# A change to a kernel

A Trainium2 kernel in raw Bass. Each change is traced through the code before it is run; then its result is given, and at the end why.

## The inputs

From the reference program:

~~~python
D_MODEL = 2048
BATCH = 1
SEQ = 256
DEPTH = 1
N_META = 16
GRID_W = 64
ROW_WIN = 8
COL_WIN = 16
NA_HEAD_DIM = 64
NA_WIDTH = D_MODEL // 2
NA_HEADS = NA_WIDTH // NA_HEAD_DIM
SSM_WIDTH = D_MODEL // 2
SSM_GROUP = 16
SSM_GROUPS = SSM_WIDTH // SSM_GROUP
SSM_STATE = 64
DT_MIN = 1e-3
DT_MAX = 1e-1
D_FF = ((8 * D_MODEL // 3 + 255) // 256) * 256
CONV_W = 3
RMS_EPS = 1e-6
IN_SPLITS = [NA_WIDTH, 2 * NA_WIDTH, 3 * NA_WIDTH, 3 * NA_WIDTH + SSM_WIDTH,
             3 * NA_WIDTH + SSM_WIDTH + D_MODEL]
IN_COLS = 3 * NA_WIDTH + SSM_WIDTH + 2 * D_MODEL
kernel_name = "hybrid_natten_s5_convffn_encoder"
_drawn_inputs = setup_inputs
def setup_inputs(seed: int = 0) -> dict:
    key = jax.random.key(seed)
    ks = jax.random.split(key, 24)
    f32 = jnp.float32
    G, N, C = SSM_GROUPS, SSM_STATE, SSM_GROUP
    def nrm(k, shape, scale):
        return jax.random.normal(k, shape, f32) * scale
    n_idx = jnp.arange(N, dtype=f32)
    lam_re = -0.5 + 0.01 * jax.random.normal(ks[5], (DEPTH, 2, G, N), f32)
    lam_im = math.pi * n_idx + 0.01 * jax.random.normal(ks[6], (DEPTH, 2, G, N), f32)
    log_step = jax.random.uniform(ks[7], (DEPTH, 2, G), f32, math.log(DT_MIN), math.log(DT_MAX))
    b_scale = (2.0 * C) ** -0.5
    c_scale = (2.0 * N) ** -0.5
    return {
        "x": nrm(ks[0], (BATCH, SEQ, D_MODEL), 1.0),
        "meta_tokens": nrm(ks[1], (N_META, D_MODEL), 1.0),
        "norm1_g": 1.0 + nrm(ks[2], (DEPTH, D_MODEL), 0.02),
        "w_in": nrm(ks[3], (DEPTH, D_MODEL, IN_COLS), D_MODEL ** -0.5),
        "na_rpb": nrm(ks[4], (DEPTH, NA_HEADS, 2 * ROW_WIN - 1, 2 * COL_WIN - 1), 0.02),
        "ssm_lam_re": lam_re,
        "ssm_lam_im": lam_im,
        "ssm_log_step": log_step,
        "ssm_b_re": nrm(ks[8], (DEPTH, 2, G, N, C), b_scale),
        "ssm_b_im": nrm(ks[9], (DEPTH, 2, G, N, C), b_scale),
        "ssm_c_re": nrm(ks[10], (DEPTH, 2, G, C, N), c_scale),
        "ssm_c_im": nrm(ks[11], (DEPTH, 2, G, C, N), c_scale),
        "ssm_d": nrm(ks[12], (DEPTH, SSM_WIDTH), 1.0),
        "w_glu": nrm(ks[13], (DEPTH, SSM_WIDTH, SSM_WIDTH), SSM_WIDTH ** -0.5),
        "w_proj_na": nrm(ks[14], (DEPTH, NA_WIDTH, D_MODEL), NA_WIDTH ** -0.5),
        "w_proj_ssm": nrm(ks[15], (DEPTH, SSM_WIDTH, D_MODEL), SSM_WIDTH ** -0.5),
        "w_out": nrm(ks[16], (DEPTH, D_MODEL, D_MODEL), D_MODEL ** -0.5),
        "norm2_g": 1.0 + nrm(ks[17], (DEPTH, D_MODEL), 0.02),
        "w_up": nrm(ks[18], (DEPTH, D_MODEL, 2 * D_FF), D_MODEL ** -0.5),
        "conv_w": nrm(ks[19], (DEPTH, CONV_W, D_FF), CONV_W ** -0.5),
        "conv_b": nrm(ks[20], (DEPTH, D_FF), 0.01),
        "w_down": nrm(ks[21], (DEPTH, D_FF, D_MODEL), D_FF ** -0.5),
        "final_g": 1.0 + nrm(ks[22], (D_MODEL,), 0.02),
    }
def setup_inputs(seed=0):
    import zlib
    import numpy as np
    out = dict(_drawn_inputs(seed))
    spreads = {}
    factors = {'norm1_g': 8.0,
     'na_rpb': 23.808,
     'ssm_lam_re': 64.0,
     'ssm_lam_im': 27.286,
     'ssm_log_step': 25.911,
     'ssm_b_re': 39.76,
     'ssm_b_im': 39.432,
     'ssm_c_re': 39.392,
     'ssm_c_im': 39.568,
     'norm2_g': 3.647,
     'conv_b': 23.946,
     'final_g': 7.971}
    for name, (base, spread) in spreads.items():
        noise = np.random.default_rng([zlib.crc32(name.encode()), seed]).standard_normal(out[name].shape)
        drawn = base * np.exp(spread * noise) if base else spread * noise
        out[name] = __import__('jax').numpy.asarray(drawn.astype(out[name].dtype))
    for name, factor in factors.items():
        out[name] = (out[name] * factor).astype(out[name].dtype)
    return out
~~~

## The kernel

This version passes the check below. Parts that the changes do not touch are left out, as marked.

~~~python
import math
from contextlib import ExitStack
import numpy as np
import concourse.bass as bass
from concourse import mybir
D_MODEL = 2048
SEQ = 256
N_META = 16
GRID_W = 64
ROW_WIN = 8
COL_WIN = 16
DH = 64
HEADS = (D_MODEL // 2) // DH
HALF = D_MODEL // 2
GROUP = 16
GROUPS = HALF // GROUP
STATE = 64
D_FF = ((8 * D_MODEL // 3 + 255) // 256) * 256
# ... lines 19 to 21 left out
DIRS = 2
P = 128
L = N_META + SEQ
LIVE = N_META - 2
NL = L - LIVE
KT = D_MODEL // P
KH = HALF // P
FT = D_FF // P
DEPTH = 4
UNIT = 1024
CB = 256
HB = 512
UKT = UNIT // CB
X_PARTS = ((0, 2), (2, 4), (4, 8), (8, 12), (12, 16))
# ... lines 36 to 38 left out
CHUNK = 4
NCH = L // CHUNK
PAIRS = GROUPS // 2
GSLOTS = 3
WSLOTS = 2
PB = P // (2 * GROUP)
TG = P // GROUP
# ... lines 46 to 53 left out
WK = N_META + GRID_ROWS * KCOLS
NB = WK - P
KB = P // 2
KA = WK - KB
KEYS_A = (slice(0, KA), slice(KB, WK))
TWO_PI_HI = 6.28125
TWO_PI_MID = 0.0019350051879882812
# ... lines 61 to 67 stand in the diff
    ACT = mybir.ActivationFunctionType
    ALU = mybir.AluOpType
    AX = mybir.AxisListType
    ds = bass.ds
    q_d = nc.dram_tensor("q_scratch", [KH, P, SEQ], F, kind="Internal").ap()
    k_d = nc.dram_tensor("k_scratch", [KH, P, 2 * WK], F, kind="Internal").ap()
# ... lines 74 to 79 stand in the diff
        def sem(name):
            return ctx.enter_context(nc.semaphore(name))
        base = (nc.sbuf_base + 31) // 32 * 32
        cursor = [base]
        def keep(name, shape, dt=F):
            t = nc.alloc_sbuf_tensor_at(name, shape, dt, offset=cursor[0])
            cursor[0] += (int(np.prod(shape[1:])) * 4 + 31) // 32 * 32
# ... lines 87 to 101 left out
        ident = keep("ident", [P, P])
# ... lines 103 to 109 left out
        sgm = keep("half_signs", [P, 2])
        eye = keep("same_channel", [P, 2, GROUP])
        arena = (cursor[0] + 31) // 32 * 32
        def at(name, off, shape, dt=F):
            assert off % 32 == 0 and arena + off + int(np.prod(shape[1:])) * 4 <= nc.sbuf_usable_end, (name, off)
            return nc.alloc_sbuf_tensor_at(name, shape, dt, offset=arena + off)
        X = at("scan_states", 0, [P, NCH // 2, DIRS * GROUPS, 2])
        prm = at("params", 0, [P, 24, P])
        pw = at("powers", 12288, [P, CHUNK + 1, 2, P])
# ... lines 119 to 128 left out
        U2 = at("u_chunks", o_y + 8704, [P, PAIRS, NCH])
        R1 = at("b_states", 52736, [P, DIRS * GROUPS, GROUP])
        C1 = at("c_states", 60928, [P, DIRS * GROUPS, GROUP])
        C2 = at("c_swapped", 69120, [P, DIRS * GROUPS, GROUP])
        pwG1 = at("pow_out", 77312, [P, DIRS * GROUPS, CHUNK])
        pwG2 = at("pow_out_im", 79360, [P, DIRS * GROUPS, CHUNK])
        aa = at("chunk_step", 81408, [P, 2, DIRS * GROUPS])
# ... lines 136 to 147 stand in the diff
        yl = at("y_loaded", o_y, [P, KH, CHUNK, NCH])
        yT = at("y_ssm", 87744, [P, KH, L])
        anh = at("attn_hi", 44032, [P, KH, NL], R)
        anl = at("attn_lo", 44032 + 8256, [P, KH, NL], R)
        strip = nc.alloc_sbuf_tensor_at("lag_strip", [P, 2, LAGS, GROUP], F, offset=o_sq)
        qm = nc.alloc_sbuf_tensor_at("q_meta", [P, KH, 2], F, offset=o_sq + 896)
        km = nc.alloc_sbuf_tensor_at("k_meta", [P, KH, N_META], F, offset=o_sq + 960)
# ... lines 155 to 160 left out
        S = at("scores", 80128, [P, 4, WK])
# ... lines 162 to 184 left out
        ps = ctx.enter_context(nc.psum_tensor("ps", [P, 8, 512], F))
# ... lines 186 to 191 left out
        s_tab = [sem(f"state_tables_loaded_{n}") for n in "bc"]
# ... lines 193 to 216 left out
        s_u = sem("u_chunks_ready")
        s_kev = sem("qkv_block_copied")
        s_kst = [sem(f"qk_stored_{i}") for i in range(2)]
        s_vtd = sem("v_block_copied")
        s_vtp = sem("v_transposed")
# ... lines 222 to 229 stand in the diff
        s_scan = sem("scan_done")
        s_gm = sem("g_made")
        s_kps = sem("strip_summed")
        s_st = sem("strip_masked")
        s_yps = sem("y_summed")
# ... lines 235 to 328 left out
        def bias_load(eng, b):
            if b > 1:
                eng.wait_ge(s_bm, b - 1)
            eng.dma_start(bi[:, b % 2, :, :], near_bias[b]).then_inc(s_bl[b % 2], 16)
        @block.sync
        def _(sp):
            def x_load(n):
                first, last = X_PARTS[n]
                sp.dma_start(x0T[:, first:last, :], tokens[:, first:last, :]).then_inc(s_x[n], 16)
            def load(base_u, k, src):
                if isinstance(base_u, int) and base_u + k < DEPTH:
                    pass
                else:
                    sp.wait_ge(s_lo, base_u + (k - DEPTH + 1))
# ... lines 343 to 345 left out
                sp.dma_start(dst, src).then_inc(s_raw[k % DEPTH], 16)
# ... lines 347 to 360 left out
            first_load(5)
            x_load(4)
            first_load(6)
            first_load(7)
            sp.dma_start(prm[:, 0:3, :], ssm_params).then_inc(s_par, 16)
# ... lines 366 to 372 stand in the diff
                else:
                    for h in range(2):
                        sp.dma_start(swapped[64 * h:64 * h + 64, gs, :], src[64 - 64 * h:128 - 64 * h, gs, :])\
                          .then_inc(s_tab[n], 16)
            for k in range(8):
                load_in(U_U, 3 * HALF, 1, (k,))
# ... lines 379 to 386 stand in the diff
                if k == 0:
                    sp.wait_ge(s_ust, 16 * 4)
# ... lines 389 to 396 stand in the diff
                if 8 <= u < 12:
                    table_load(1, u - 8)
            for i in range(ITERS_IN):
                load_in(U_Q, 0, i)
            def y_store(t):
                sp.wait_ge(s_yge, t + 1)
                sp.dma_start(y_d[t, :, :, :, :, :].rearrange("b g j c n -> (g j c) b n"),
                             U2[:, PB * t:PB * (t + 1), :]).then_inc(s_yst[t % 2], 16)
            def y_load(t):
                sp.wait_ge(s_yst[t % 2], 16 * (t // 2 + 1))
                for j in range(CHUNK):
                    sp.dma_start(yl[:, t, j, :], y_d[t, :, :, j, :, :].rearrange("b g c n -> (b g) c n")).then_inc(s_yl, 16)
            for i in range(4):
                load_in(U_G, 4 * HALF, i)
            for t in range(KH):
# ... lines 412 to 415 left out
                if t == 2:
                    for n in range(2):
                        sp.wait_ge(s_kst[n], 16 * 8)
                        sp.wait_ge(s_vst[n], 16 * 4)
                    sp.wait_ge(s_gm, KH // 2)
# ... lines 421 to 423 left out
                elif t == 5:
                    sp.wait_ge(s_gm, KH)
# ... lines 426 to 446 left out
            with sp.Fori(0, FT // 4) as i:
                for k in range(16):
                    col = i * (2 * CB) + ((k // 8) * CB + (k % 8 // 4) * D_FF)
                    load(U_UP + 16 * i, k, kblock(w_up[0], col, k % 4))
            for half in range(2):
                with sp.Fori(0, FT // 4) as i:
                    for k in range(4):
                        src = w_down[0][ds(i * (4 * P) + k * P, P), half * UNIT:(half + 1) * UNIT]
                        load((U_DOWN + FT * half) + 4 * i, k, src)
            for h in range(2):
                sp.wait_ge(s_oc[h], 1)
                sp.dma_start(out[0, 0:P, h * HALF:(h + 1) * HALF], otok[:, 0, h * HALF:(h + 1) * HALF]).then_inc(s_out, 16)
            for c in range(2):
                for h in range(2):
                    sp.wait_ge(s_oc[h], c + 2)
                    sp.dma_start(out[0, P:SEQ, cols_of(h, c)], otok[:, 1, cols_of(h, c)]).then_inc(s_out, 16)
            sp.wait_ge(s_out, 96)
        def hi_unit(act, base_u, k):
# ... lines 465 to 467 left out
            act.activation(slot(whi, k), slot(raw, k), ACT.Copy).then_inc(s_hi, 1)
        def lo_unit(pool, base_u, k):
            pool.wait_ge(s_hi, base_u + (k + 1))
            pool.tensor_tensor(slot(wlo, k), slot(raw, k), slot(whi, k).bitcast(F), ALU.subtract).then_inc(s_lo, 1)
# ... lines 472 to 476 left out
        def _(pool):
# ... lines 478 to 515 left out
            def bias_reach(b):
# ... lines 517 to 519 left out
                for ht in range(4):
                    last = pool.tensor_tensor(
# ... lines 522 to 541 left out
        def _(act):
# ... lines 543 to 554 left out
            def x_hi(n):
                act.wait_ge(s_x[n], 16)
                for k in range(*X_PARTS[n]):
                    act.activation(hnh[:, k, :], x0T[:, k, :], ACT.Copy, scale=gains[:, k:k + 1]).then_inc(s_nh, 1)
# ... lines 559 to 602 left out
            def v_copy(i, k):
# ... lines 604 to 610 left out
                act.activation(vm[:, 4 * i + 2 * k:4 * i + 2 * k + 2, :].rearrange("p a b -> p (a b)"),
                               ps[0:N_META, b, 0:CB], ACT.Copy, scale=tsp[0:N_META, 0:1]).then_inc(s_vcp, 1)
            def v_store(i, k):
                act.wait_ge(s_vcp, 2 * i + (k + 1 + SEED))
                col = i * (2 * CB) + k * CB
                act.dma_start(v_d[:, :, col:col + CB].rearrange("h p c -> p h c"), vst[k][0:KA, 0:2, :]).then_inc(s_vst[k], 16)
                act.dma_start(o_d[:, col:col + CB], vst[k][:, 2, :]).then_inc(s_vst[k], 16)
            def v_blocks(i):
                for k in range(2):
# ... lines 620 to 624 left out
                    for h in range(2):
                        last = act.activation(window(stg[:, k, :, :], h), window_source(2 * k, h), ACT.Copy)
                    last.then_inc(s_vtd, 1)
# ... lines 628 to 630 left out
                    elif i:
                        v_copy(i - 1, 1)
                        v_store(i - 1, 1)
            for i in range(ITERS_IN):
                v_blocks(i)
            v_copy(ITERS_IN - 1, 1)
            def store_block(n):
# ... lines 638 to 657 stand in the diff
            act.wait_ge(s_pd, 1)
            for t in range(KH):
# ... lines 660 to 667 stand in the diff
                    hi_unit(act, U_K + DEPTH, 2 * t + 3)
            def q_copy(n):
                act.wait_ge(s_used, U_Q + 4 * (n + 1))
                act.wait_ge(s_kst[n % 2], 32 * (n // 2 + 2))
                banks = 2 * ((n + 1) % 2)
# ... lines 673 to 675 left out
                act.activation(qm[:, 2 * n:2 * n + 2, :], ps[:, banks:banks + 2, 0:2], ACT.Copy).then_inc(s_qev, 1)
# ... lines 677 to 679 left out
            def gate_copy(n):
                act.wait_ge(s_used, U_G + 4 * (n + 1))
                banks = 2 * ((n + 1) % 2)
                act.activation(gate_na[:, 2 * n:2 * n + 2, :], ps[:, banks:banks + 2, 0:NL], ACT.Copy).then_inc(s_ga, 1)
# ... lines 684 to 694 left out
            for t in range(KH):
                hi_unit(act, U_G + 4 * G_SCAN + DEPTH, t)
                act.wait_ge(s_yps, t + 1)
                act.activation(U2[:, PB * t:PB * (t + 1), :], ps[:, 4:4 + PB, 0:NCH], ACT.Gelu_apprx_tanh).then_inc(s_yge, 1)
            def att_exp(b):
                act.wait_ge(s_nm, b + 1 + SEED)
                for ht in range(4):
                    last = act.activation(S[:, ht, :], S[:, ht, :], ACT.Exp,
                                          bias=stat[:, 0, ht:ht + 1], accum_out=stat[:, 1, ht:ht + 1])
                last.then_inc(s_e, 1)
            def att_hi(b):
                act.wait_ge(s_pv, b + 1 + SEED)
                for t in range(2):
                    last = act.activation(by_query(anh[:, b, 2:NL])[:, t, :, :],
                                          ps[:, t, 2 * WK:2 * WK + P].rearrange("p (r c) -> p r c", c=QCOLS), ACT.Copy)
                last.then_inc(s_ah, 1)
# ... lines 711 to 713 left out
            def y_order():
# ... lines 715 to 717 left out
                act.activation(ygh[:, :, :], yT[:, :, LIVE:L], ACT.Copy).then_inc(s_ygh, 1)
# ... lines 719 to 733 left out
            act.activation(ptm[:, :], ps[0:N_META, 2, 0:2 * HEADS], ACT.Copy).then_inc(s_m6, 1)
# ... lines 735 to 739 left out
            for q in range(2):
# ... lines 741 to 755 left out
                for m in range(4):
                    act.wait_ge(s_z, 4 * q + m + 1)
                    act.activation(zh[:, 4 * q + m, :], mt[:, m, :], ACT.Copy).then_inc(s_zh, 1)
# ... lines 759 to 849 left out
        def _(dve):
            for seeded in (s_nl, s_g, s_nm, s_al, s_mx, s_h1, s_fm, s_fl):
                dve.sem_inc(seeded, SEED)
            def lo(unit):
                lo_unit(dve, U_U, unit)
# ... lines 855 to 879 left out
            def gate_block(gate, f, two_banks):
                dve.tensor_tensor(gate[:, f:f + 2, :], two_banks,
                                  rstd[:, LIVE:L].unsqueeze(1).to_broadcast([P, 2, NL]), ALU.mult).then_inc(s_g, 1)
            def u_block(n):
                dve.wait_ge(s_used, U_U + max(4 * (n + 1), 7 + n))
                bank = U_BANKS[n]
                src = ps[:, bank:bank + 2, 0:L].rearrange("p k (c j) -> p k j c", j=CHUNK)
                by = rstd[:, :].rearrange("p (c j) -> p j c", j=CHUNK).unsqueeze(1).to_broadcast([P, 2, CHUNK, NCH])
                dve.tensor_tensor(un[:, 2 * n:2 * n + 2, :, :], src, by, ALU.mult).then_inc(s_u, 1)
            def k_block(n):
# ... lines 890 to 897 left out
                dve.tensor_tensor(km[:, 2 * n:2 * n + 2, :], ps[:, 0:2, 0:N_META],
                                  rstd[:, 0:N_META].unsqueeze(1).to_broadcast([P, 2, N_META]), ALU.mult).then_inc(s_kev, 1)
            def norm(which, n):
                dve.wait_ge(s_ss, which + 1)
                dve.tensor_scalar(rstd[:, 0:n], ps[:, 6, 0:n], 1.0 / D_MODEL, EPS, ALU.mult, ALU.add).then_inc(s_var, 1)
# ... lines 903 to 906 left out
            def mul(o, a, b):
                dve.tensor_tensor(o, a, b, ALU.mult)
# ... lines 909 to 940 left out
            dve.tensor_scalar(v(10), v(5), 1.0 / (2 * math.pi), ROUND, ALU.mult, ALU.add).then_inc(s_pcp, 1)
# ... lines 942 to 954 left out
            dve.tensor_scalar(qsc[0:2, 2:3], ps[0:2, 7, 6:7], SCALE, None, ALU.mult).then_inc(s_tsp, 1)
# ... lines 956 to 961 left out
            mul(a1[0], v(6), v(10))
            mul(a1[1], v(6), v(8))
            dve.drain()
            cmul(a2, a1, a1, tmp)
            lo(17)
            cmul((pw[:, 3, 0, :], pw[:, 3, 1, :]), a2, a1, tmp)
# ... lines 968 to 973 stand in the diff
            mul(v(17), v(1), v(1))
            dve.drain()
            dve.tensor_tensor(v(16), v(16), v(17), ALU.add)
            mul(v(18), v(15), v(0))
            mul(v(19), a1[1], v(1))
            mul(v(20), a1[1], v(0))
            mul(v(21), v(15), v(1))
# ... lines 981 to 997 left out
            lo(22)
            mul(parts[2], w_re, q_im)
            mul(parts[3], w_im, q_re)
            dve.drain()
            dve.tensor_tensor(gq[:, 1:CHUNK, 0, :], parts[0], parts[1], ALU.subtract)
            dve.tensor_tensor(gq[:, 1:CHUNK, 1, :], parts[2], parts[3], ALU.add)
            dve.drain()
# ... lines 1005 to 1014 stand in the diff
            dve.tensor_scalar(aa[:, 1, :], pw[:, CHUNK, 1, :], sgm[:, 1:2], None, ALU.mult)
            dve.drain()
            dve.memset(X[:, 0, :, 0], 0.0).then_inc(s_pd, 1)
            dve.wait_ge(s_const, 2)
            for b in range(PB):
                rs = slice(32 * b, 32 * b + 32)
                dve.tensor_copy(eye[rs, :, :].rearrange("p g c -> p (g c)"), ident[rs, rs])
            shape = [P, DIRS, TG, CHUNK, GROUP]
            def by_tile(table, t):
# ... lines 1024 to 1026 left out
            def matrices(dst, pa, ta, pb, tb, t, pick):
                o = dst.rearrange("p d e (j c) -> p d e j c", c=GROUP)
                u = t1[:, :, :, :].rearrange("p d e (j c) -> p d e j c", c=GROUP)
                for d in range(DIRS):
                    mul(o[:, d], by_tile(pa, t)[:, d].unsqueeze(3).to_broadcast(shape[:1] + shape[2:]),
                        pick(ta, t)[:, d].unsqueeze(2).to_broadcast(shape[:1] + shape[2:]))
                    mul(u[:, d], by_tile(pb, t)[:, d].unsqueeze(3).to_broadcast(shape[:1] + shape[2:]),
                        pick(tb, t)[:, d].unsqueeze(2).to_broadcast(shape[:1] + shape[2:]))
# ... lines 1035 to 1052 stand in the diff
            w_make(1)
            lo(34)
            lo(35)
            def s_copy(t):
                dve.wait_ge(s_sps, t + 1)
                src = ps[:, 6:8, 0:PB * NCH].rearrange("p g (b n m) -> p g b n m", b=PB, m=2)[:, :, :, ::-1, ::-1]
                for m in range(2):
                    last = dve.tensor_copy(arriving(1, t, m), src[:, :, :, 0:NCH // 2 - m, m])
                last.then_inc(s_ssb, 1)
            for t in range(KH):
# ... lines 1063 to 1072 left out
                elif t == KH - 2:
                    dve.wait_ge(s_tab[1], 96)
# ... lines 1075 to 1092 left out
            dve.nop().then_inc(s_scan, 1)
            def strip_out(t):
# ... lines 1095 to 1100 left out
                same = strip[:, :, CHUNK - 1, :]
                dve.scalar_tensor_tensor(out=same, in0=eye[:, :, :], scalar=dcol[:, t:t + 1], in1=same,
                                         op0=ALU.mult, op1=ALU.add).then_inc(s_st, 1)
# ... lines 1104 to 1133 left out
            def att_scores(b):
# ... lines 1135 to 1139 left out
                for t in range(2):
                    last = dve.scalar_tensor_tensor(out=S[:, t:4:2, :], in0=ps[:, 0:2, WK * t:WK * (t + 1)],
# ... lines 1142 to 1145 left out
            def att_norm(b):
# ... lines 1147 to 1149 left out
                for ht in range(4):
                    last = dve.tensor_scalar(S[:, ht, :], S[:, ht, :], stat[:, 1, ht:ht + 1], None, ALU.mult)
# ... lines 1152 to 1158 left out
            def att_lo(b):
                dve.wait_ge(s_ah, b + 1)
                for t in range(2):
                    last = dve.tensor_tensor(by_query(anl[:, b, 2:NL])[:, t, :, :],
# ... lines 1163 to 1240 left out
            for i in range(4):
                for k in range(2):
                    dve.wait_ge(s_used, 8 * i + (U_OUT + 4 * (k + 1)))
                    for m in range(2):
                        h = xT[:, ds(4 * i + (2 * k + m), 1), LIVE:L].rearrange("p k n -> p (k n)")
                        last = dve.tensor_tensor(h, h, ps[:, 2 * k + m, 0:NL], ALU.add)
# ... lines 1247 to 1305 left out
            for t in range(2):
                h2_add(t, 1, 0)
                h2_gain(t, 1, 0)
                if t:
                    dve.wait_ge(s_dn, 4)
                    for half in range(2):
                        dve.tensor_tensor(htok[:, 1, cols_of(1, 1)][:, half_of(half)], otok[:, 1, cols_of(1, 1)][:, half_of(half)],
                                          ps[:, 7, half_of(half)], ALU.add).then_inc(s_h2, 1)
# ... lines 1314 to 1329 left out
        def _(pe):
            for seeded in (s_pv, s_vtp):
                pe.sem_inc(seeded, SEED)
            mm = nc.tensor.matmul
            def half_unit(base_u, k, q, units, m, xh, xl, lo, n, bank, by_tile=False):
                if m == 0:
                    pe.wait_ge(s_lo, base_u + (k + 1))
                for t in range(UKT):
# ... lines 1338 to 1345 left out
                    ins = mm(o, slot(wlo, k)[:, cols], xh[:, kt, lo:lo + n], start=False, stop=kt == units * UKT - 1)
                if m == 1:
                    ins.then_inc(s_used, 1)
# ... lines 1349 to 1367 left out
            def scale_sum():
                pe.wait_ge(s_xss, 4)
                mm(ps[:, 6, 0:L], ones[:, :], sq[:, 0, :], start=True, stop=True).then_inc(s_ss, 1)
            def scale_transposes():
# ... lines 1372 to 1379 left out
                nc.tensor.transpose(ps[0:2, 7, 6:7], prq[0:1, SEQ:SEQ + 2], ident[0:1, 0:1]).then_inc(s_ptp, 1)
# ... lines 1381 to 1383 left out
            def v_transposes(i, k):
# ... lines 1385 to 1389 left out
                for m in range(2):
                    for t in range(2):
                        first = WK * t + KB * t
                        nc.tensor.transpose(ps[0:KA, b, t * CB + m * P:t * CB + (m + 1) * P],
                                            stg[:, k % 2, m, first:first + KA], ident[:, :])
                    ins = nc.tensor.transpose(ps[:, b + 1, m * P:(m + 1) * P], stg[:, k % 2, m, KA:KA + P], ident[:, :])
                ins.then_inc(s_vtp, 1)
            def v_blocks(i, start):
                for k in range(2):
                    if start and k:
# ... lines 1400 to 1424 stand in the diff
                for d in range(DIRS):
# ... lines 1426 to 1438 stand in the diff
            for t in range(KH):
                chunk_in(t)
                if t + 1 < KH:
# ... lines 1442 to 1450 stand in the diff
                elif n:
                    pe.wait_ge(s_qev, n - 1)
                product(U_Q, 4 * n, 4, hnh, hnl, LIVE, NL, (2 * ((n + 1) % 2), 2 * ((n + 1) % 2) + 1))
            for n in range(G_SCAN):
                if n < 2:
                    pe.wait_ge(s_qev, 3 + n)
                else:
# ... lines 1458 to 1463 stand in the diff
                for d in (1, 0):
                    for b in range(PB):
                        o = ps[32 * b:32 * b + 32, 2, 0:2 * LAGS * GROUP].rearrange("p (g s) -> p g s", g=2)
                        first = (CHUNK - 1) * GROUP * (1 - d)
                        ins = mm(o[:, :, first:first + CHUNK * GROUP],
                                 R1[:, GROUPS * d + TG * t + 2 * b:GROUPS * d + TG * t + 2 * b + 2, :].rearrange("p g c -> p (g c)"),
                                 Gn[:, t % GSLOTS, d, 2 * b:2 * b + 2, :], start=d == 1, stop=d == 0, skip_group_check=True)
                ins.then_inc(s_kps, 1)
            def chunk_out(t):
# ... lines 1473 to 1481 left out
                for j in range(CHUNK):
                    for b in range(PB):
                        rs = slice(32 * b, 32 * b + 32)
                        for g in range(2):
                            ins = mm(ps[64 * g:64 * g + 64, 4 + b, 0:NCH],
                                     strip[rs, g, CHUNK - 1 - j:2 * CHUNK - 1 - j, :].rearrange("p l c -> p (l c)"),
                                     un[rs, t, j, :], start=False, stop=j == CHUNK - 1, skip_group_check=True)
                ins.then_inc(s_yps, 1)
# ... lines 1490 to 1511 left out
            def meta_scores():
                pe.wait_ge(s_yge, KH)
                for h in range(HEADS):
                    b, hh = h // 2, h % 2
                    hs = slice(DH * hh, DH * (hh + 1))
                    ins = mm(ps[0:2, 4 + hh, b * N_META:(b + 1) * N_META], qm[hs, b, :], km[hs, b, :], start=True, stop=True)
                ins.then_inc(s_m1, 1)
            def scores(b):
# ... lines 1520 to 1523 left out
                for t in range(2):
                    for hh in range(2):
                        hs = slice(DH * hh, DH * (hh + 1))
                        ins = mm(ps[:, hh, WK * t:WK * (t + 1)], qs[hs, j, t * P:(t + 1) * P],
                                 ks[hs, j, WK * t:WK * (t + 1)], start=True, stop=True)
                ins.then_inc(s_qk, 1)
            def probs_t(b):
# ... lines 1531 to 1536 left out
                for hh in range(2):
                    first = 2 * WK * hh + KA
                    ins = nc.tensor.transpose(ps[:, 5, P * hh:P * (hh + 1)], joint[:, first:first + P], ident[:, :])
                ins.then_inc(s_ptps, 1)
            def values(b):
# ... lines 1542 to 1544 left out
                for part in range(2):
                    for t in range(2):
                        other = slice(KB * t, KB * (t + 1))
                        for hh in range(2):
                            hs = slice(DH * hh, DH * (hh + 1))
                            o = ps[hs, t, 2 * WK:2 * WK + P]
                            if part == 0:
                                col = slice(P * (2 * hh + t), P * (2 * hh + t + 1))
                                mm(o, va[0:KA, j, t, hs], PA[0:KA, col], start=True, stop=False, skip_group_check=True)
                            else:
                                ins = mm(o, vb[other, j, hs], PB2[other, P * hh:P * (hh + 1)], start=False, stop=True,
# ... lines 1556 to 1579 left out
            for h in range(HEADS):
                b, hh = h // 2, h % 2
                ins = nc.tensor.transpose(ps[0:N_META, 2, 2 * h:2 * h + 2], sm[:, hh, b, :], ident[0:2, 0:2])
# ... lines 1583 to 1586 left out
            for h in range(HEADS):
                b, hh = h // 2, h % 2
                hs = slice(DH * hh, DH * (hh + 1))
                ins = mm(ps[hs, 3, 2 * b:2 * b + 2], vm[:, b, hs], ptm[:, 2 * h:2 * h + 2], start=True, stop=True)
# ... lines 1591 to 1613 left out
            def norm_sum():
                pe.wait_ge(s_sqa, KT)
                mm(ps[:, 6, 0:NL], ones[:, :], sqj[:, 0:NL], start=True, stop=True).then_inc(s_ss, 1)
# ... lines 1617 to 1632 left out
            def h1_transposes(h):
                for t in range(2):
                    for c in range(2):
                        for k in range(4):
                            ins = nc.tensor.transpose(ps[:, 4 + 2 * t + c, k * P:(k + 1) * P],
                                                      xT[:, 8 * h + 4 * c + k, N_META + t * P:N_META + (t + 1) * P], ident[:, :])
                        ins.then_inc(s_ht, 1)
            pe.wait_ge(s_fm, FT - 2 + SEED)
            for kt in range(FT):
                pe.wait_ge(s_lo, U_DOWN + kt + 1)
                pe.wait_ge(s_fl, kt + 1 + SEED)
                for t in range(2):
                    for c in range(2):
                        ins = down(0, kt, t, c)
                ins.then_inc(s_used, 1)
# ... lines 1648 to 1654 left out
            for kt in range(FT - DEPTH):
                pe.wait_ge(s_lo, U_DOWN + FT + kt + 1)
                for t in range(2):
                    for c in range(2):
                        ins = down(1, kt, t, c)
                ins.then_inc(s_used, 1)
            for kt in range(FT - DEPTH, FT):
                pe.wait_ge(s_lo, U_DOWN + FT + kt + 1)
                for c in range(2):
                    ins = down(1, kt, 0, c)
                    if kt == FT - 1:
                        ins.then_inc(s_dn, 1)
            for c in range(2):
                for kt in range(FT - DEPTH, FT):
                    ins = down(1, kt, 1, c)
                ins.then_inc(s_dn, 1)
# ... lines 1671 to 1673 left out
def _near_bias(rpb):
# ... lines 1675 to 1682 left out
    return np.stack(by_half, axis=4).reshape(HEADS // 2, P, 4, GRID_ROWS * KCOLS)
def layouts(inputs):
    a = {name: np.asarray(inputs[name]) for name in inputs}
    tokens = np.concatenate([a["meta_tokens"], a["x"][0]], axis=0)
    lam_step = [a["ssm_lam_re"][0], a["ssm_lam_im"][0],
                np.broadcast_to(a["ssm_log_step"][0][:, :, None], (DIRS, GROUPS, STATE))]
    by_state = np.stack([v.transpose(2, 0, 1).reshape(STATE, DIRS * GROUPS) for v in lam_step], axis=1)
# ... lines 1690 to 1695 stand in the diff
        "ssm_params": np.concatenate([by_state, by_state], axis=0),
        "skip_cols": _by_partition(a["ssm_d"][0]),
# ... lines 1698 to 1703 stand in the diff
    for name in _WEIGHTS:
        out[name] = a[name]
    return {name: np.ascontiguousarray(v) for name, v in out.items()}
def kernel(**inputs):
    import numpy as _np
# ... lines 1709 to 1720 left out
~~~

## The check

Each version is built for the chip and then run in the instruction-level simulator with its race detector on. The run must end, and the outputs must be finite and agree with the reference within bounds. A version can fail by a data race, a semaphore race, a deadlock, NaN or inf, wrong values, a read of memory that it has not written, or a refusal by the build. The simulator fills memory that was never written with NaN and refuses most reads of bytes that still belong to an earlier tile.

## Change 1, to the kernel above

~~~diff
--- before.py
+++ after.py
@@ -61,7 +61,7 @@
 TWO_PI_LO = 2 * math.pi - TWO_PI_HI - TWO_PI_MID
 ROUND = 1.5 * 2 ** 23
 PI_BELOW = 3.1415925
-def encoder_block(nc, tokens, gain_cols, ssm_params, skip_cols, conv_cols, b_rows, c_rows, near_bias, w_in, w_glu,
+def encoder_block(nc, tokens, gain_cols, ssm_params, skip_cols, conv_cols, b_rows, b_cols, c_rows, near_bias, w_in, w_glu,
                   w_proj_na, w_proj_ssm, w_out, w_up, w_down, final_g, out):
     F = mybir.dt.float32
     R = mybir.dt.float32r
@@ -74,6 +74,7 @@
     v_d = nc.dram_tensor("v_scratch", [2, KA, HALF], F, kind="Internal").ap()
     o_d = nc.dram_tensor("v_other_scratch", [P, HALF], F, kind="Internal").ap()
     u_d = nc.dram_tensor("u_scratch", [KH, P, CHUNK, NCH], F, kind="Internal").ap()
+    p_d = nc.dram_tensor("power_scratch", [KH, DIRS, PB, 2 * CHUNK, P], F, kind="Internal").ap()
     y_d = nc.dram_tensor("y_scratch", [KH, PB, 2, CHUNK, GROUP, NCH], F, kind="Internal").ap()
     ctx = ExitStack()
     with ctx:
@@ -136,12 +137,11 @@
         dcol = at("d_columns", 82432, [P, KH])
         gmask = at("group_mask", 82560, [P, 2, LAGS, GROUP])
         t1 = at("t1", 83456, [P, DIRS, TG, CHUNK * GROUP])
-        R2 = at("b_swapped", 87552, [P, DIRS * GROUPS, GROUP])
-        pwW1 = at("pow_in", 95744, [P, DIRS * GROUPS, CHUNK])
-        pwW2 = at("pow_in_im", 97792, [P, DIRS * GROUPS, CHUNK])
         xsq = (tr, at("x_squares", o_y + 8704, [P, DEPTH, L]))
-        Wn = at("w_nat", 99840, [P, WSLOTS, DIRS, TG, CHUNK * GROUP])
-        WT = at("w_tr", 108032, [P, DIRS, PB, P])
+        BT = at("b_by_channel", 87552, [P, WSLOTS, DIRS, PB, 2, STATE])
+        PT = at("powers_by_channel", 95744, [P, WSLOTS, DIRS, PB, 2, STATE])
+        WT = at("w_in_states", 103936, [P, WSLOTS, DIRS, PB, 2, STATE])
+        pst = at("powers_by_group", 95744, [P, CHUNK, 2, STATE])
         stg = at("qkv_stage", 112128, [P, 2, 2, 2 * WK])
         Gn = at("g_nat", 87552, [P, GSLOTS, DIRS, TG, CHUNK * GROUP])
         gate_na = at("gate_na", 101888, [P, KT, NL])
@@ -222,8 +222,12 @@
         s_vcp = sem("v_copied")
         s_vst = [sem(f"v_stored_{i}") for i in range(2)]
         s_wm = sem("w_made")
-        s_wtp = sem("w_transposed")
-        s_wts = sem("w_copied")
+        s_pwk = sem("powers_known")
+        s_pwt = sem("powers_transposed")
+        s_pwc = sem("powers_copied")
+        s_pws = sem("powers_stored")
+        s_bt = [sem(f"b_by_channel_loaded_{n}") for n in range(WSLOTS)]
+        s_pt = [sem(f"powers_by_channel_loaded_{n}") for n in range(WSLOTS)]
         s_sps = sem("chunk_inputs_summed")
         s_ssa = sem("chunk_inputs_copied_fwd")
         s_ssb = sem("chunk_inputs_copied_bwd")
@@ -366,7 +370,7 @@
             sp.dma_start(dcol[:, :], skip_cols).then_inc(s_par, 16)
             sp.dma_start(cvw[:, :], conv_cols).then_inc(s_par, 16)
             def table_load(n, piece):
-                same, swapped, src = ((R1, R2, b_rows), (C1, C2, c_rows))[n]
+                same, swapped, src = ((R1, None, b_rows), (C1, C2, c_rows))[n]
                 gs = slice(GROUPS * (piece % 2), GROUPS * (piece % 2 + 1))
                 if piece < 2:
                     sp.dma_start(same[:, gs, :], src[:, gs, :]).then_inc(s_tab[n], 16)
@@ -379,8 +383,16 @@
                 if k == 4:
                     sp.wait_ge(s_nl, KT + SEED)
                     sp.wait_ge(s_xsq, 4)
-                if k >= 4:
+                if 4 <= k < 6:
                     table_load(0, k - 4)
+            def w_load(t):
+                n = t % WSLOTS
+                if t >= WSLOTS:
+                    sp.wait_ge(s_wm, t - WSLOTS + 1)
+                sp.dma_start(BT[:, n, :, :, :, :].rearrange("p d b r n -> p (d b r n)"), b_cols[t]).then_inc(s_bt[n], 16)
+                for q in range(2 * CHUNK):
+                    sp.dma_start(PT[GROUP * q:GROUP * (q + 1), n, :, :, :, :].rearrange("p d b r n -> p (d b) (r n)"),
+                                 p_d[t, :, :, q, :].rearrange("d b x -> (d b) x").unsqueeze(0).to_broadcast([GROUP, DIRS * PB, P])).then_inc(s_pt[n], 16)
             load_in(U_V, 2 * HALF, 0)
             for k in range(8):
                 load_in(U_V, 2 * HALF, 1, (k,))
@@ -389,8 +401,20 @@
                 g, j = k // CHUNK, k % CHUNK
                 sp.dma_start(U2[64 * g + GROUP * j:64 * g + GROUP * (j + 1), :, :],
                              u_d[:, :, j, :].rearrange("k (b g c) n -> g c (k b) n", b=PB, g=2)[g]).then_inc(s_u2, 16)
+            sp.wait_ge(s_pwc, 1)
+            for t in range(KH):
+                for d in range(DIRS):
+                    sp.dma_start(p_d[t, d, :, :, :].rearrange("b (g j) x -> (b g) (j x)", g=2),
+                                 pst[64 * d + TG * t:64 * d + TG * (t + 1), :, :, :].rearrange("p j r n -> p (j r n)"))\
+                      .then_inc(s_pws, 16)
             for u in range(16):
                 load_in(U_K, HALF, u // 8, (u % 8,))
+                if u == 0:
+                    sp.wait_ge(s_pws, 16 * DIRS * KH)
+                if u < 2:
+                    w_load(u)
+                elif u % 2 == 1 and u < 15:
+                    w_load((u + 1) // 2)
                 if u == 8:
                     for n in range(2):
                         sp.wait_ge(s_vst[n], 16 * 4)
@@ -638,20 +662,12 @@
                 act.wait_ge(s_kev, n + 1)
                 for m in range(2):
                     act.dma_start(k_d[2 * n + m, :, :], stg[:, n % 2, m, :]).then_inc(s_kst[n % 2], 16)
-            def wt_copy(t):
-                act.wait_ge(s_wtp, t + 1)
-                if t:
-                    act.wait_ge(s_sps, t)
-                for d in range(DIRS):
-                    last = act.activation(WT[:, d, :, :].rearrange("p b s -> p (b s)"), ps[:, 2 + d, :], ACT.Copy)
-                last.then_inc(s_wts, 1)
             def s_copy(t):
                 act.wait_ge(s_sps, t + 1)
                 src = ps[:, 4:6, 0:PB * NCH].rearrange("p g (b n m) -> p g b n m", b=PB, m=2)
                 for m in range(2):
                     last = act.activation(arriving(0, t, m), src[:, :, :, 0:NCH // 2 - m, m], ACT.Copy)
                 last.then_inc(s_ssa, 1)
-            wt_copy(0)
             v_store(ITERS_IN - 1, 1)
             hi_unit(act, U_K + DEPTH, 0)
             hi_unit(act, U_K + DEPTH, 1)
@@ -660,8 +676,6 @@
                 s_copy(t)
                 if 2 * t + 2 < 16:
                     hi_unit(act, U_K + DEPTH, 2 * t + 2)
-                if t + 1 < KH:
-                    wt_copy(t + 1)
                 if t % 2 == 1:
                     store_block(t // 2)
                 if 2 * t + 3 < 16:
@@ -968,6 +982,7 @@
             u_block(3)
             lo(18)
             cmul((pw[:, 4, 0, :], pw[:, 4, 1, :]), a2, a2, tmp)
+            dve.nop().then_inc(s_pwk, 1)
             lo(19)
             dve.tensor_scalar(v(15), a1[0], 1.0, None, ALU.subtract)
             mul(v(16), v(0), v(0))
@@ -1005,10 +1020,7 @@
             for d in range(DIRS):
                 lo(23 + d)
                 dq = slice(GROUPS * d, GROUPS * (d + 1))
-                kin = pw[:, 1:CHUNK + 1, :, dq] if d else pw[:, CHUNK:0:-1, :, dq]
                 kout = gq[:, CHUNK - 1::-1, :, dq] if d else gq[:, :, :, dq]
-                dve.tensor_copy(pwW1[:, dq, :], kin[:, :, 0, :].rearrange("p k q -> p q k"))
-                dve.tensor_scalar(pwW2[:, dq, :], kin[:, :, 1, :].rearrange("p k q -> p q k"), sgm[:, 0:1], None, ALU.mult)
                 dve.tensor_scalar(pwG1[:, dq, :], kout[:, :, 0, :].rearrange("p k q -> p q k"), sgm[:, 1:2], None, ALU.mult)
                 dve.tensor_scalar(pwG2[:, dq, :], kout[:, :, 1, :].rearrange("p k q -> p q k"), -1.0, None, ALU.mult)
             dve.tensor_copy(aa[:, 0, :], pw[:, CHUNK, 0, :])
@@ -1035,18 +1047,36 @@
                 dve.drain()
                 return dve.tensor_tensor(dst, dst, t1[:, :, :, :], ALU.add)
             def w_make(t):
+                n = t % WSLOTS
+                dve.wait_ge(s_bt[n], 16 * (t // WSLOTS + 1))
+                dve.wait_ge(s_pt[n], 16 * 2 * CHUNK * (t // WSLOTS + 1))
                 if t >= WSLOTS:
-                    dve.wait_ge(s_wtp, t - WSLOTS + 1)
-                matrices(Wn[:, t % WSLOTS, :, :, :], pwW1, R1, pwW2, R2, t, by_tile).then_inc(s_wm, 1)
+                    dve.wait_ge(s_sps, t - WSLOTS + 1)
+                flat = lambda table: table[:, n, :, :, :, :].rearrange("p d b r n -> p (d b) r n")
+                by_re, by_im = (flat(PT)[:, :, r:r + 1, :].to_broadcast([P, DIRS * PB, 2, STATE]) for r in range(2))
+                part = t1[:, :, :, :].rearrange("p d e (r n) -> p (d e r n)", n=STATE)\
+                    .rearrange("p (q r n) -> p q r n", r=2, n=STATE)
+                mul(flat(WT), by_re, flat(BT))
+                mul(part, by_im, flat(BT)[:, :, ::-1, :])
+                dve.drain()
+                dve.tensor_tensor(flat(WT)[:, :, 0, :], flat(WT)[:, :, 0, :], part[:, :, 0, :], ALU.subtract)
+                dve.tensor_tensor(flat(WT)[:, :, 1, :], flat(WT)[:, :, 1, :], part[:, :, 1, :], ALU.add).then_inc(s_wm, 1)
                 dve.drain()
             def g_make(t):
                 if t >= GSLOTS:
                     dve.wait_ge(s_yps, t - GSLOTS + 1)
                 matrices(Gn[:, t % GSLOTS, :, :, :], pwG1, C1, pwG2, C2, t, tile_of).then_inc(s_gm, 1)
                 dve.drain()
-            for n in range(25, 32):
+            lo(25)
+            lo(26)
+            dve.wait_ge(s_pwt, 1)
+            by_k = ps[:, 6, :].rearrange("p (k x) -> p k x", k=CHUNK)
+            by_j = pst[:, :, :, :].rearrange("p j r n -> p j (r n)")
+            dve.tensor_copy(by_j[64:128], by_k[64:128])
+            last = dve.tensor_copy(by_j[0:64], by_k[0:64, ::-1, :])
+            last.then_inc(s_pwc, 1)
+            for n in range(27, 32):
                 lo(n)
-            dve.wait_ge(s_tab[0], 96)
             w_make(0)
             lo(32)
             lo(33)
@@ -1400,25 +1430,27 @@
                         pe.wait_ge(s_u, 4)
                     pe.wait_ge(s_vtd, 2 * i + (k - 1 + SEED))
                     product(U_V + 8 * i, 4 * k, 4, hnh, hnl, 0, L, (2 * k, 2 * k + 1))
+                    if not start:
+                        pe.wait_ge(s_pwc, 1)
                     if k or not start:
                         v_transposes(i, k - 1)
+            def power_transposes():
+                pe.wait_ge(s_pwk, 1)
+                for k in range(CHUNK):
+                    for r in range(2):
+                        col = P * k + STATE * r
+                        ins = nc.tensor.transpose(ps[:, 6, col:col + STATE], pw[0:STATE, 1 + k, r, :],
+                                                  ident[0:STATE, 0:STATE])
+                ins.then_inc(s_pwt, 1)
             v_blocks(0, True)
+            power_transposes()
             with pe.Fori(1, ITERS_IN) as i:
                 v_blocks(i, False)
             def dense(u, xlo, n, banks):
                 for m in range(2):
                     half_unit(U_U, u, u % 4, 4, m, hnh, hnl, xlo, n, banks + m)
-            def w_trans(t):
+            def chunk_in(t):
                 pe.wait_ge(s_wm, t + 1)
-                if t:
-                    pe.wait_ge(s_wts, t)
-                for d in range(DIRS):
-                    for b in range(PB):
-                        ins = nc.tensor.transpose(ps[:, 2 + d, P * b:P * (b + 1)],
-                                                  Wn[:, t % WSLOTS, d, 2 * b:2 * b + 2, :].rearrange("p g s -> p (g s)"), ident[:, :])
-                ins.then_inc(s_wtp, 1)
-            def chunk_in(t):
-                pe.wait_ge(s_wts, t + 1)
                 if t:
                     pe.wait_ge(s_ssa, t)
                     pe.wait_ge(s_ssb, t)
@@ -1426,13 +1458,12 @@
                     for b in range(PB):
                         for g in range(2):
                             hs = slice(64 * g, 64 * g + 64)
-                            ins = mm(ps[:, 4 + 2 * d + g, NCH * b:NCH * (b + 1)], WT[hs, d, b, :], U2[hs, PB * t + b, :],
+                            ins = mm(ps[:, 4 + 2 * d + g, NCH * b:NCH * (b + 1)], WT[hs, t % WSLOTS, d, b, :, :].rearrange("p r n -> p (r n)"), U2[hs, PB * t + b, :],
                                      start=True, stop=True)
                 ins.then_inc(s_sps, 1)
             pe.wait_ge(s_vtd, 3 + SEED)
             dense(U_K, 0, L, 0)
             v_transposes(ITERS_IN - 1, 1)
-            w_trans(0)
             dense(U_K + 1, 0, L, 0)
             pe.wait_ge(s_vcp, 4 + SEED)
             pe.wait_ge(s_u2, 16 * 8)
@@ -1442,9 +1473,7 @@
                     if t % 2 == 1:
                         pe.wait_ge(s_kev, (t + 1) // 2)
                     dense(U_K + 2 * t + 2, 0, L, 0)
-                    w_trans(t + 1)
                     dense(U_K + 2 * t + 3, 0, L, 0)
-            pe.wait_ge(s_wts, KH)
             for n in range(4):
                 if n == 1:
                     pe.wait_ge(s_kev, 4)
@@ -1458,6 +1487,7 @@
                     pe.wait_ge(s_ga, n - 1)
                 product(U_G, 4 * n, 4, hnh, hnl, LIVE, NL, (2 * ((n + 1) % 2), 2 * ((n + 1) % 2) + 1))
             def kernels(t):
+                pe.wait_ge(s_tab[0], 32)
                 pe.wait_ge(s_gm, t + 1)
                 if t:
                     pe.wait_ge(s_st, t)
@@ -1690,6 +1720,9 @@
     b = [v[0].transpose(2, 0, 1, 3).reshape(STATE, DIRS * GROUPS, GROUP) for v in (a["ssm_b_re"], a["ssm_b_im"])]
     c = [v[0].transpose(3, 0, 1, 2).reshape(STATE, DIRS, KH, GROUPS // KH, GROUP).transpose(0, 2, 1, 3, 4)
          .reshape(STATE, DIRS * GROUPS, GROUP) for v in (a["ssm_c_re"], a["ssm_c_im"])]
+    b_cols = np.stack([a["ssm_b_re"][0], a["ssm_b_im"][0]]).reshape(2, DIRS, KH, PB, 2, STATE, GROUP)
+    b_cols = np.broadcast_to(b_cols.transpose(2, 4, 6, 1, 3, 0, 5)[:, :, None],
+                             (KH, 2, CHUNK, GROUP, DIRS, PB, 2, STATE))
     out = {
         "tokens": tokens.T.reshape(KT, P, L).transpose(1, 0, 2),
         "gain_cols": np.concatenate([_by_partition(a["norm1_g"][0]), _by_partition(a["norm2_g"][0])], axis=1),
@@ -1698,6 +1731,7 @@
         "conv_cols": np.concatenate([_by_partition(a["conv_w"][0, n]) for n in range(CONV_W)]
                                     + [_by_partition(a["conv_b"][0])], axis=1),
         "b_rows": np.concatenate(b, axis=0),
+        "b_cols": b_cols.reshape(KH, P, DIRS * PB * 2 * STATE),
         "c_rows": np.concatenate(c, axis=0),
         "near_bias": _near_bias(a["na_rpb"][0]),
     }
~~~

### Trace

**Step 1. The hunks in order.**
- Signature: gains `b_cols` between `b_rows` and `c_rows`.
- DRAM: new `p_d` [8, 2, 4, 8, 128].
- SBUF: `R2`, `pwW1`, `pwW2` and `Wn` leave. `BT` (87552), `PT` (95744) and `WT` (103936) come with two slots each, and `pst` (95744) is new.
- Semaphores: `s_wtp` and `s_wts` leave. `s_pwk`, `s_pwt`, `s_pwc`, `s_pws`, `s_bt[2]` and `s_pt[2]` come.
- sync: only `R1` is loaded for table 0, in two pieces. It also stores `pst` to `p_d` and runs `w_load(0..7)` among the K loads.
- ACT: `wt_copy` leaves.
- DVE: a `nop` increments `s_pwk`, PSUM is copied to `pst`, and `w_make` is new.
- PE: `power_transposes` into bank 6, waits on `s_pwc`, `w_trans` leaves, `chunk_in` reads a slotted `WT`, `kernels` waits on `s_tab[0]`.
- Host: `b_cols`.

**Step 2. Layout in bytes.** One slot of `BT`, `PT` or `WT` is 2·4·2·64·4 = 4096. `BT` covers 87552..95744, `PT` 95744..103936 and `WT` 103936..112128, where `stg` starts. The old tables covered exactly 87552..112128. `pst` is 4·2·64·4 = 2048 and lies inside `PT` slot 0. `Gn` covers 87552..99840, over `BT` and `PT` slot 0. `gate_na` covers 101888..118400, over part of `PT` slot 1, `WT` and `stg`.

**Step 3. Does a `PT` load overwrite `pst` while it is still being stored?** The stores are 8·2 DMAs of 16, so 256. `sp.wait_ge(s_pws, 16 * DIRS * KH)` asks for 256 at u = 0, before `w_load(0)`. The full count means every store has landed, which also orders the `p_d` reads after its writes.

**Step 4. Are the powers complete when PE reads them?** `dve.nop().then_inc(s_pwk, 1)` follows `cmul((pw[:, 4, ...` directly. The Trainium skill's PSUM page warns that an increment on a nop is no completion signal; a drain is. The body of `cmul` is left out. The printed uses give evidence: `cmul(a2, a1, a1, tmp)`, then one independent `lo(17)`, then a `cmul` that reads `a2`. Elsewhere in the parameter steps the code puts an explicit `dve.drain()` before dependent reads, so `cmul` most likely ends with its own drain. The nop then follows an idle engine. This stays the weakest link.

**Step 5. Transposes and copy.** Input `pw[0:STATE, 1 + k, r, :]` is [64, 128], the identity is [64, 64] and the output is [128, 64]. Columns 128k+64r run 0..511, one bank. Partition 64d+group holds power 1+k. The copy keeps the order on partitions 64..127 (powers 1,2,3,4) and reverses 0..63 (4,3,2,1). The old `kin` was `1:CHUNK + 1` for d = 1 and `CHUNK:0:-1` for d = 0, so they match. VectorE may read PSUM, and there is one PSUM input.

**Step 6. Is bank 6 free?** The norm sum and the u blocks may use it. PE waits `s_u` 4 in `v_blocks(0, True)` before `power_transposes`, so the u reads are over. `v_transposes(0, 0)` comes before and `v_transposes(1, -1)` after `pe.wait_ge(s_pwc, 1)`. The line that sets `b` is left out. With products in banks 0..3 the even block would be 4,5 and the odd one 6,7, and only the odd one reuses bank 6. That is consistent, though not printed. `chunk_in` uses bank 6 later, behind the same wait.

**Step 7. Can the new waits form a cycle?** U units are 0..15, V 16..31, K 32..47.
- PE reaches `power_transposes` after unit 23, which needs `lo(23)`; DVE gives `s_pwk` between `lo(18)` and `lo(19)`.
- DVE waits `s_pwt` after `lo(26)`. The loads of 25 and 26 need `s_lo` of 22 and 23, and their high parts need older slots used, units 21 and 22, consumed before the transposes.
- PE then needs `lo(27)`, which follows the copy. sync waits `s_pwc` after load 31, which needs only `lo(27)`.

No edge turns back.

**Step 8. Shapes of the DRAM trip.** Store: `p_d[t, d]` as (b g) by (j x) is [8, 512]; the source is 8 partitions of 512, with group 8t+2b+g. Load: for q = 4g+j, source [8, 128] is broadcast to [16, 8, 128], and the target is partitions 16q..16q+15. Row 64g+16j+c thus gets the power of (g, j). All eight q cover 128 partitions. A repeated source is allowed, and the partition stays in dim 0.

**Step 9. `w_load` and `w_make` by hand.**
- t = 0 at u = 0 and t = 1 at u = 1. DVE asks `s_bt` 16 and `s_pt` 128 on each slot.
- t = 2 at u = 3 waits `s_wm` 1, so `w_make(0)` is over with slot 0. Then DVE asks 32 and 256.
- t = 7 at u = 13 waits `s_wm` 6; DVE asks 64 and 512, the totals of four rounds.

Each later round starts only after the earlier full count was consumed, so mixed partial increments cannot meet a wait. For `w_make(t+2)`, sync must have passed load 35+2t, needing `s_lo` of 32+2t. DVE's wait `s_sps` ≥ t+1 implies unit 33+2t was already consumed. `chunk_in(t)` needs only `s_wm` t+1 and the copies of t−1, so no circular wait appears. The exact place of the call in the loop is left out; any place in trip t works.

**Step 10. Arithmetic and local hazards.** `part` is 1024 elements, viewed 8·2·64, equal to `t1`. Slot r = 0 becomes pr·br − pi·bi and r = 1 becomes pr·bi + pi·br. A drain separates products from sums, and another ends the function before `t1` is reused. `WT` is rewritten only after `s_sps` t−1. `lhsT` is [64, 128] with rows (j c) and columns (r n), as the old transpose gave. Host axes (kh, g, j, c, d, b, r, n) agree with `BT`.

**Step 11. Later overlaps.** `Gn` follows the last `w_make` on DVE if `g_make` starts at KH−2, as the `s_tab[1]` wait suggests; all `BT`/`PT` DMAs were awaited by then. `gate_copy` waits `s_used` of G, issued by PE after every `chunk_in`. `pw` shares bytes with `X`, but wide writes to `X` come after `s_sps`, later on PE than the transposes. The early memset covers bytes 0..1023 only.

**Step 12. Removed waits.** `R1` now counts 2·16 = 32, and `kernels` asks 32. Banks 2,3 have no transposes any more, so dropping `s_wts` leaves only V readers, covered by `s_vtd` 3+SEED. The caller of `encoder_block` is left out; the dict order matches the signature. Eight semaphores come and two go; the total is not printed.

**Step 13. Weighing.** No fault is established. The riskiest new access is PE's read of `pw` behind the nop, closed if `cmul` ends in a drain; the riskiest reuse, `PT` over `pst`, is closed by the wait for 256 on `s_pws`. A pass is expected, with a data race on `pw` or bank 6 as the main alternative.

Verdict before the run: it passes the check (chance of passing: 77 in 100).

### Result

The version passed the check.

## Why change 1 passed

A near version failed with a data race:

~~~text
PsumBankConflict: PSUM bank conflict (core 0): Activation READ(ps) and the earlier PE WRITE(ps) both use PSUM bank 5, partitions 0-31, and nothing orders them: the earlier instruction is PE instruction #607 and engine Activation is only synchronized with PE instructions through #603.
Prior Instruction I-5443 :  PE Matmult out=[dt.float32@ps_set+3008:[[4096, 128], [1, 64]]] in=[dt.float32@ident_59_set:[[128, 64], [1, 64]], dt.float32@powers_70_set+640:[[1280, 64], [1, 128]]] start_tensor_calc=True stop_tensor_calc=True is_transpose=True tile_size=(64, 128) tile_position=(0, 0) 
[cut]
~~~

From that version to this one:

~~~diff
--- before.py
+++ after.py
@@ -1071,9 +1071,8 @@
             lo(26)
             dve.wait_ge(s_pwt, 1)
-            upper = [ps[:, 5 + 2 * h, CB:2 * CB].rearrange("p (k x) -> p k x", k=2) for h in range(2)]
+            by_k = ps[:, 6, :].rearrange("p (k x) -> p k x", k=CHUNK)
             by_j = pst[:, :, :, :].rearrange("p j r n -> p j (r n)")
-            for h in range(2):
-                dve.tensor_copy(by_j[64:128, 2 * h:2 * h + 2, :], upper[h][64:128])
-                last = dve.tensor_copy(by_j[0:64, 2 - 2 * h:4 - 2 * h, :], upper[h][0:64, ::-1, :])
+            dve.tensor_copy(by_j[64:128], by_k[64:128])
+            last = dve.tensor_copy(by_j[0:64], by_k[0:64, ::-1, :])
             last.then_inc(s_pwc, 1)
             for n in range(27, 32):
@@ -1432,4 +1431,6 @@
                     pe.wait_ge(s_vtd, 2 * i + (k - 1 + SEED))
                     product(U_V + 8 * i, 4 * k, 4, hnh, hnl, 0, L, (2 * k, 2 * k + 1))
+                    if not start:
+                        pe.wait_ge(s_pwc, 1)
                     if k or not start:
                         v_transposes(i, k - 1)
@@ -1438,6 +1439,6 @@
                 for k in range(CHUNK):
                     for r in range(2):
-                        col = CB + P * (k % 2) + STATE * r
-                        ins = nc.tensor.transpose(ps[:, 5 + 2 * (k // 2), col:col + STATE], pw[0:STATE, 1 + k, r, :],
+                        col = P * k + STATE * r
+                        ins = nc.tensor.transpose(ps[:, 6, col:col + STATE], pw[0:STATE, 1 + k, r, :],
                                                   ident[0:STATE, 0:STATE])
                 ins.then_inc(s_pwt, 1)
~~~

The easiest place to break is the PSUM home of the power transposes. They run between two V blocks, while ACT copies one block out. `v_transposes` fills all 512 columns of bank `b`, on partitions `0:KA`, and columns 0..255 of `b + 1`.

The near version used the spare upper columns of banks 5 and 7. Its message shows this: `ps_set+3008` is 5·512 + 448, the column `CB + P * (k % 2) + STATE * r` at k = 1, r = 1, and `powers_70_set+640` is `pw[.., 2, 1, :]`. Activation reads bank 5, synchronized with PE only through #603 while the write is #607. The reader is likely `v_copy` of the first V block. Disjoint columns do not help: the rule is per bank and 32-partition quadrant, from the PSUM skill page, and the message names bank and partitions 0-31.

This version writes only `ps[:, 6, col:col + STATE]`, off the first block's pair. The next block likely uses banks 6 and 7. There `if not start: pe.wait_ge(s_pwc, 1)` holds its transposes until DVE has done `last.then_inc(s_pwc, 1)`. Earlier bank-6 readers, the norm and perhaps u blocks, precede the `s_pwk` nop on DVE. That the wait alone is needed is not run.

The trace in hindsight. Step 6 decided it: bank 6 is off the first block's pair, and `s_pwc` guards the next. Its 4,5 / 6,7 split was inferred, the line setting `b` being left out; the message's bank 5 fits it.

Step 12 is false: "covered by `s_vtd` 3+SEED". By the pattern `2 * i + (k - 1 + SEED)`, that count covers the third V block, banks 0 and 1. Banks 2 and 3, read for the fourth, need 4+SEED; the printed `pe.wait_ge(s_vcp, 4 + SEED)` covers them, since ACT reads them before its last `v_copy`.

Steps 4, 9 and 11 rest on the left-out `cmul` body and call places. The pass settles the nop doubt for the simulator only; on the chip it stays open.

To carry over. When new transposes borrow spare PSUM columns between existing blocks, list every other engine reading or writing that whole bank and quadrant around that moment, and find what orders them: before the new write, before the next reader and before the next writer of the bank.
